# A change to a kernel

A Trainium2 kernel in raw Bass. Each change is traced through the code before it is run; then its result is given, and at the end why.

## The inputs

From the reference program:

~~~python
D_MODEL = 1024
BATCH = 1
SEQ = 256
DEPTH = 2
N_MIXERS = 2
N_GDN_LAYERS = (DEPTH + 1) // 2
N_SB_LAYERS = DEPTH // 2
GDN_HEAD_DIM = 128
GDN_QK_HEADS = D_MODEL // 128
GDN_V_HEADS = 2 * GDN_QK_HEADS
GDN_KEY_DIM = GDN_QK_HEADS * GDN_HEAD_DIM
GDN_VAL_DIM = GDN_V_HEADS * GDN_HEAD_DIM
GDN_CONV_K = 4
GDN_CONV_DIM = 2 * GDN_KEY_DIM + GDN_VAL_DIM
GDN_IN_DIM = GDN_CONV_DIM + GDN_VAL_DIM + 2 * GDN_V_HEADS
GDN_CHUNK = 64
SB_HEAD_DIM = 128
SB_HEADS = D_MODEL // SB_HEAD_DIM
SB_DIM = SB_HEADS * SB_HEAD_DIM
SB_BLOCK = 128
FF_DIM = 7 * D_MODEL // 2
N_EXPERTS = 8
TOP_K = 2
DEEPNORM_ALPHA = (2.0 * DEPTH) ** 0.25
DEEPNORM_BETA = (8.0 * DEPTH) ** -0.25
LN_EPS = 1e-5
RMS_EPS = 1e-6
kernel_name = 'hybrid_gdn_stickbreak_moe_deepnorm'
~~~

The reference program's inputs, by name, type and shape:

~~~text
x: float32 [1, 256, 1024]
gdn_w_in: float32 [1, 1024, 6176]
gdn_conv_w: float32 [1, 4, 4096]
gdn_a_log: float32 [1, 16]
gdn_dt_bias: float32 [1, 16]
gdn_norm_w: float32 [1, 128]
gdn_w_out: float32 [1, 2048, 1024]
sb_w_in: float32 [1, 1024, 3072]
sb_w_out: float32 [1, 1024, 1024]
ffn_w_gate: float32 [1, 1024, 3584]
ffn_w_up: float32 [1, 1024, 3584]
ffn_w_down: float32 [1, 3584, 1024]
moe_router: float32 [1, 1024, 8]
moe_w_gate: float32 [1, 8, 1024, 3584]
moe_w_up: float32 [1, 8, 1024, 3584]
moe_w_down: float32 [1, 8, 3584, 1024]
ln_g: float32 [2, 2, 1024]
ln_b: float32 [2, 2, 1024]
~~~

## The kernel

This version passes the check below. Parts that the changes do not touch are left out, as marked.

~~~python
from contextlib import ExitStack
import concourse.bass as bass
from concourse import mybir
ALU = mybir.AluOpType
ACT = mybir.ActivationFunctionType
AX_X = mybir.AxisListType.X
F32 = mybir.dt.float32
F32R = mybir.dt.float32r
I32 = mybir.dt.int32
ds = bass.ds
P = 128
SEQ = 256
NT = SEQ // P
D = 1024
KD = D // P
# ... lines 16 to 26 left out
NE = 8
TOPK = 2
SBH = 8
MAX_OVER = 3
ROUNDS = NE + MAX_OVER + 1
ALPHA = 4.0 ** 0.25
LN_EPS = 1e-5
RMS_EPS = 1e-6
SCALE = float(P) ** -0.5
# ... lines 36 to 66 left out
    def __init__(self, sem, names, lead=False):
        self.sem = sem
# ... lines 69 to 71 left out
    def after(self, name, turn=0):
        return turn * len(self.names) + self.names.index(name) + 1 + self.lead
def hybrid_trunk(nc, x, gdn_w_in, gdn_conv_w, gdn_a_log, gdn_dt_bias, gdn_norm_w, gdn_w_out,
                 sb_w_in, sb_w_out, ffn_w_gate, ffn_w_up, ffn_w_down,
                 moe_router, moe_w_gate, moe_w_up, moe_w_down, ln_g, ln_b, out):
    with ExitStack() as ctx:
        def sb(name, shape, dt=F32, where=ctx):
            return where.enter_context(nc.sbuf_tensor(name, shape, dt))
        def sem(name):
            return ctx.enter_context(nc.semaphore(name))
# ... lines 82 to 84 left out
        X = sb("X", [P, NT, D])
# ... lines 86 to 98 left out
        ps = ctx.enter_context(nc.psum_tensor("ps", [P, 8, 512], F32))
# ... lines 100 to 125 left out
        inv = X[:, 0, :].rearrange("p (i c) -> p i c", c=SUB)
        ttc = X[:, 1, :].rearrange("p (h c) -> p h c", c=SUB)
        later = zs[1][:].rearrange("p t n -> p (t n)")
        cacc_qk = later.rearrange("p (c m s) -> p c m s", c=2, s=SEQ)
        blocks = X[:, 1, :].rearrange("p (i j) -> p i j", j=SUB)
# ... lines 131 to 141 left out
        lnrow = sb("lnrow", [P, 2, D], F32, late)
# ... lines 143 to 146 left out
        Yh = sb("Yh", [P, D], F32R, late)
        Yl = sb("Yl", [P, D], F32R, late)
# ... lines 149 to 160 left out
        vs = sb("vs", [P, NT, D], F32, fs)
# ... lines 162 to 164 left out
        sb("unused", [P, 3 * D], F32, fs)
# ... lines 166 to 168 left out
        fm = ExitStack()
        sb("under_deep_units", [P, 2 * (DEEP - SPLIT), UNIT], F32, fm)
        rows_in = sb("rows_in", [P, D], F32, fm)
        hs1 = sb("hs1", [P, 1, 512], F32, fm)
        hTh1 = sb("hTh1", [P, 1, 4, P], F32R, fm)
        hTl1 = sb("hTl1", [P, 1, 4, P], F32R, fm)
        hTh2 = sb("hTh2", [P, 1, 4, P], F32R, fm)
        hTl2 = sb("hTl2", [P, 1, 4, P], F32R, fm)
        back = sb("back", [P, SEQ], F32R, fm)
        tokens = sb("tokens", [P, SEQ], F32, fm)
        rt = {n: sb("rt_" + n, [P, NT, NE], F32, fm) for n in
              ("lg", "eq1", "ca", "l2", "eq2", "c2", "mask", "past", "slot")}
        oh = sb("oh", [P, TOPK, NT, NE], F32, fm)
        ohs = sb("ohs", [P, TOPK, NT, NE], F32, fm)
        rs = {n: sb("rs_" + n, [P, NT, 1], F32, fm) for n in
              ("m1", "i1", "m2", "i2", "df", "ex", "sm")}
        ov = sb("ov", [P, NE], F32, fm)
        ovp = sb("ovp", [P, NE], F32, fm)
        base = sb("base", [P, NE], F32, fm)
        over_at = sb("over_at", [P, NE], F32, fm)
        before = sb("before", [P, NE, NE], F32, fm)
        ovb = sb("ovb", [P, NE, NE], F32, fm)
        ind = sb("ind", [P, MAX_OVER, NE], F32, fm)
        slots = sb("slots", [P, TOPK, NT], F32, fm)
        sloti = sb("sloti", [P, TOPK * NT], I32, fm)
        metas = sb("metas", [P, TOPK, NT, 2], F32, fm)
        meta = sb("meta", [P, ROUNDS, 2], F32, fm)
        lgT = hs1[0:NE, 0, 0:SEQ]
        far = sb("far", [P, NT], F32, fm)
        at0 = sb("at0", [P, NT], F32, fm)
# ... lines 199 to 204 stand in the diff
        raw_in = [sem(f"raw_in{i}") for i in range(RAW)]
        hi_done = sem("hi_done")
        first_hi = sem("first_hi")
        first_in = [sem(f"first_in{k}") for k in range(4)]
        lo_done = sem("lo_done")
        unit_used = sem("unit_used")
        zeroed, sent, meta_sent, meta_in, rows_sem = (sem(n) for n in ("zeroed", "sent", "meta_sent", "meta_in", "rows_sem"))
# ... lines 212 to 249 left out
        moe = {n: sem("moe_" + n) for n in names}
        v_copied, q_copied, k_copied = sem("v_copied"), sem("q_copied"), sem("k_copied")
        score_done, abs_done, decay_done, log_done, plus_done, plus_cut = (
            sem(n) for n in ("score_done", "abs_done", "decay_done", "log_done", "plus_done", "plus_cut"))
        later_done, capped, prob_done, prob_cut, mixed, mixed_hi, mixed_lo = (
            sem(n) for n in ("later_done", "capped", "prob_done", "prob_cut", "mixed", "mixed_hi", "mixed_lo"))
        R_pe = Stages(sem("R_pe"), ["lgT", "lg", "rk", "tot"])
        R_act = Stages(sem("R_act"), ["rwh", "ex"])
# ... lines 258 to 268 stand in the diff
            return w[ds(r0, 256), :].rearrange("(k p) n -> p k n", p=P)
        def split_slot(j):
            if U_FFN <= j < U_SBIN + 2:
                return (j + 1) % DEEP
            return j % DEEP if j >= U_MOE else j % SPLIT
        def unit_hi(j):
            s = split_slot(j)
            return w_hi[:, s, :] if s < SPLIT else w_hi_more[:, s - SPLIT, :]
# ... lines 277 to 289 left out
        def _(sp):
# ... lines 291 to 293 left out
            for t in range(NT):
                sp.dma_start(X[:, t], x[0, t * P:(t + 1) * P, :]).then_inc(x_in[t], 16)
# ... lines 296 to 298 left out
            for c, (kind, i) in enumerate(CHUNKS):
# ... lines 300 to 307 left out
                if c == 6:
                    sp.wait_ge(cst_step, CST)
                    for b in range(ROUNDS):
                        sp.dma_start(by_slot[b * P:(b + 1) * P, :].rearrange("p (a n) -> p a n", n=256),
                                     zeros[:].bitcast(F32).unsqueeze(1).broadcast_to([P, 4, 256])).then_inc(zeroed, 16)
                    sp.dma_start(meta_by_slot.rearrange("(p r) c -> p (r c)", r=ROUNDS),
                                 zeros[:, 0:2 * ROUNDS].bitcast(F32)).then_inc(zeroed, 16)
# ... lines 315 to 319 left out
            for t in range(NT):
                sp.dma_start(X[:, t], x[0, t * P:(t + 1) * P, :]).then_inc(x_back, 16)
# ... lines 322 to 335 left out
            def ffn(base, turn, wg, wu, wd):
                first_chunk(base, turn, wg, wu)
                with sp.Fori(0, FC - 1) as c:
# ... lines 339 to 341 left out
            for c, (part, i) in enumerate(SB_CHUNKS):
                for half in range(2):
                    load(U_SBIN + 2 * c + half, 0, cols(sb_w_in[0], half, part * D + 512 * i), 4)
# ... lines 345 to 349 left out
            def weights(e):
                return wg_all[ds(e * D, D), :], wu_all[ds(e * D, D), :], wd_all[ds(e * FF, FF), :]
            def slot_rows(r):
                sp.wait_ge(K_pe.sem, K_pe.after("x1", r - 1))
                sp.dma_start(rows_in[:], by_slot[ds(r * P, P), :]).then_inc(rows_sem, 16)
            def expert(r, e):
                wg, wu, wd = weights(e)
                first_chunk(U_MOE, FC * r, wg, wu)
                with sp.Fori(0, FC - 1) as c:
# ... lines 359 to 363 left out
            with sp.Fori(0, FC - 1) as c:
                chunk(U_MOE, 0, wg, wu, wd, c)
            sp.wait_ge(sent, 16 * TOPK * NT)
            slot_rows(1)
            sp.wait_ge(meta_sent, 16 * TOPK * NT)
            sp.dma_start(meta[:], meta_by_slot.rearrange("(r p) c -> p r c", p=P)).then_inc(meta_in, 16)
            last_down(U_MOE, 0, wd)
            with sp.Fori(1, NE) as e:
                expert(e, e)
            sp.wait_ge(R_dve.sem, R_dve.after("ni"))
            n = sp.value_load(idi[0:1, 0:1], min_val=NE, max_val=NE + MAX_OVER)
            with sp.If(n > NE):
                with sp.Fori(NE, n) as r:
                    e = sp.value_load(idi[0:1, ds(r - (NE - 1), 1)], min_val=0, max_val=NE - 1)
# ... lines 378 to 381 left out
            for t in range(NT):
                for half in range(2):
                    w = slice(half * 512, half * 512 + 512)
                    sp.wait_ge(ln_dve[3].sem, ln_dve[3].after(f"b{t}{half}"))
                    sp.dma_start(out[0, t * P:(t + 1) * P, w], X[:, t, w]).then_inc(out_done, 16)
            sp.wait_ge(out_done, 16 * 2 * NT)
        @block.gpsimd
        def _(pool):
# ... lines 390 to 406 left out
            cut(LE, [[1, P]], 0, -1, ALU.is_ge)
            cut(GT, [[-1, P]], 0, 1, ALU.is_gt)
            cut(LT, [[1, P]], 0, -1, ALU.is_gt)
            cut(NGE, [[-1, P]], 0, 1, ALU.is_ge)
# ... lines 411 to 417 left out
            for t, half in PASSES:
                for gr in (2 * half, 2 * half + 1):
                    nc.gpsimd.tensor_tensor(et[:, group(t, gr), :], LE.unsqueeze(1).broadcast_to([P, HPG, P]),
                                            g[:, t, HPG * gr:HPG * gr + HPG].unsqueeze(2).broadcast_to([P, HPG, P]),
                                            ALU.mult).then_inc(seg_done, 1)
            for p, (t, half) in enumerate(PASSES):
                for s, gr in enumerate((2 * half, 2 * half + 1)):
# ... lines 425 to 427 left out
                    nc.gpsimd.affine_select(out=e, in_=e, compare_op=ALU.is_ge, fill=0.0, base=0,
# ... lines 429 to 431 left out
                    nc.gpsimd.tensor_tensor(e, e, cc[:, t, HPG * gr:HPG * gr + HPG].unsqueeze(2).broadcast_to([P, HPG, P]),
                                            ALU.mult).then_inc(mask_done, 1)
            pool.wait_ge(packed, 4)
            for j in range(SUB - 1):
# ... lines 436 to 440 left out
                nc.gpsimd.tensor_tensor(tmp, blocks[:, j + 1:SUB, j:j + 1].broadcast_to([P, left, j + 1]),
                                        inv[:, j:j + 1, 0:j + 1].broadcast_to([P, left, j + 1]), ALU.mult)\
# ... lines 443 to 457 left out
            for i in range(4):
                zv = zs[i // 2][:, :, (i % 2) * 512:(i % 2) * 512 + 512].rearrange("p t (h d) -> p t h d", d=P)
                pool.wait_ge(z_done, i + 1)
                nc.gpsimd.tensor_tensor(zv, zv, nw[:].unsqueeze(1).unsqueeze(1).broadcast_to([P, NT, HPG, P]), ALU.mult)\
                  .then_inc(zn_done, 1)
            pool.wait_ge(zeroed, 16 * (ROUNDS + 1))
            pool.wait_ge(R_dve.sem, R_dve.after("si"))
            for k in range(TOPK):
                for t in range(NT):
                    at = bass.IndirectOffsetOnAxis(ap=sloti[:, k * NT + t:k * NT + t + 1], axis=0)
                    nc.gpsimd.indirect_dma_start(out=by_slot, out_offset=at, in_=X[:, t, :], in_offset=None)\
                      .then_inc(sent, 16)
            pool.wait_ge(R_dve.sem, R_dve.after("p2"))
            for k in range(TOPK):
                for t in range(NT):
                    at = bass.IndirectOffsetOnAxis(ap=sloti[:, k * NT + t:k * NT + t + 1], axis=0)
                    nc.gpsimd.indirect_dma_start(out=meta_by_slot, out_offset=at, in_=metas[:, k, t, :], in_offset=None)\
# ... lines 475 to 480 stand in the diff
            for S in (dense, moe):
                act.sem_inc(S["s"], 1)
                act.sem_inc(S["hh"], 1)
            def hi(j, turn=0):
                act.wait_ge(raw_sem(j), raw_count(j, turn))
                first = isinstance(turn, int) and turn == 0
                if j < U_FFN:
                    act.wait_ge(unit_used, units(j - SPLIT))
                elif j < U_FFN + 6 and first:
                    if j == U_FFN:
# ... lines 491 to 507 left out
                nc.scalar.activation(unit_hi(j), raw_slot(j), ACT.Copy).then_inc(hi_done, 1)
            def transposed(k, t, th, banks):
                for half in range(2):
                    act.wait_ge(xt_pe, 4 * k + 2 * t + half + 1)
                    nc.scalar.activation(th[:, 4 * half:4 * half + 4, t * P:(t + 1) * P],
                                         ps[:, banks[t] + half, :].rearrange("p (k s) -> p k s", s=P),
                                         ACT.Copy).then_inc(xt_hi, 1)
            def layer_norm(k, th=None, banks=None):
                nc.scalar.activation(warm[:, k], rw[:, 0, 0:1], ACT.Sqrt, scale=0.0)
                for t in range(NT):
                    act.wait_ge(ln_dve[k].sem, ln_dve[k].after(f"ag{t}"))
                    nc.scalar.activation(sdev[:, t], mv[:, t, 1:2], ACT.Sqrt, bias=LN_EPS).then_inc(ln_act[k].sem, 1)
                    if th is not None:
# ... lines 521 to 526 left out
            def first_tap(n):
# ... lines 528 to 539 left out
                for m in range(4):
                    last = nc.scalar.activation(cacc[:, m, :], ps[:, bank + m // 2, (m % 2) * SEQ:(m % 2 + 1) * SEQ], ACT.Copy,
# ... lines 542 to 572 left out
            for k in range(4):
                act.wait_ge(first_in[k], 16)
                nc.scalar.activation(unit_hi(0)[:, k * 512:k * 512 + 512], raw_slot(0)[:, k * 512:k * 512 + 512], ACT.Copy)\
# ... lines 576 to 579 left out
            nc.scalar.activation(bah[:], baw, ACT.Copy).then_inc(S_act.sem, 1)
# ... lines 581 to 620 left out
            nc.scalar.activation(rwh[:], rw[:], ACT.Copy).then_inc(R_act.sem, 1)
# ... lines 622 to 644 left out
            nc.scalar.activation(t11[bb, :, bb], t11[bb, :, 0:SUB], ACT.Copy).then_inc(t11_b, 1)
            act.wait_ge(x32_done, 1)
            nc.scalar.activation(y32[bb].rearrange("p h c -> p (h c)"), ps[bb, 4:6, :].rearrange("p b n -> p (b n)"), ACT.Copy,
# ... lines 648 to 651 left out
            nc.scalar.activation(tt[0:SUB, :, bb], ps[0:SUB, 4:6, :].rearrange("p b (h c) -> p (b h) c", c=SUB), ACT.Copy)\
# ... lines 653 to 655 left out
            nc.scalar.activation(t11[bb, :, 0:SUB], ps[bb, 4:6, :].rearrange("p b (h c) -> p (b h) c", c=SUB), ACT.Copy)\
# ... lines 657 to 659 left out
            def level64(src, dst, i, **kw):
                return nc.scalar.activation(dst, ps[src, 4 + i, :].rearrange("p (h c) -> p h c", c=64), ACT.Copy, **kw)
# ... lines 662 to 669 left out
            def w0_out(gr):
# ... lines 671 to 673 left out
                nc.scalar.activation(ab[:, gr % 2, 0], ps[:, 4 + gr, :], ACT.Copy).then_inc(w0s_done, 1)
            def state_out(gr):
                act.wait_ge(S_done, gr + 1)
                nc.scalar.activation(ab[:, gr % 2, 1], ps[:, 4 + gr, :], ACT.Copy).then_inc(Ss_done, 1)
            def q1_out(gr):
                act.wait_ge(QS_done, gr + 1)
                act.wait_ge(r_done, gr + 1)
                for h in range(HPG):
                    last = nc.scalar.activation(vh[:, gr, 1, h, :], ps[:, 2 + gr % 2, h * P:(h + 1) * P], ACT.Copy,
                                                scale=eg1[:, HPG * gr + h:HPG * gr + h + 1])
                last.then_inc(q1_done, 1)
            def w1_out(gr):
                act.wait_ge(w1_done, gr + 1)
                nc.scalar.activation(ab[:, gr % 2, 1], ps[:, 4 + gr, :], ACT.Copy).then_inc(w1s_done, 1)
            def out_squares(gr, t):
# ... lines 689 to 691 left out
                for h in range(HPG):
                    last = nc.scalar.activation(X[:, 0, h * P:(h + 1) * P], vh[:, gr, t, h, :], ACT.Square,
# ... lines 694 to 699 left out
            def out_hi(c):
# ... lines 701 to 703 left out
                nc.scalar.activation(oTh[:, c % 4].rearrange("p a b -> p (a b)"), ps[:, 2 + c % 2, :], ACT.Copy)\
# ... lines 705 to 762 left out
            def hidden(S, n, hTh, banks):
                act.wait_ge(S["t"], n + 2)
                nc.scalar.activation(hTh[:].rearrange("p t m d -> p t (m d)"), ps[:, banks, :], ACT.Copy).then_inc(S["hh"], 1)
            def ffn(base):
# ... lines 767 to 779 left out
                with act.Fori(1, FC - 2) as c:
# ... lines 781 to 794 left out
            def values(i):
                act.wait_ge(unit_used, units(U_SBIN + (11 if i else 1)))
                bank = 0 if i else 4
                nc.scalar.activation(vs[:, :, 512 * i:512 * i + 512], ps[:, bank:bank + 2, :], ACT.Copy).then_inc(v_copied, 1)
            def queries(i):
                act.wait_ge(unit_used, units(U_SBIN + (7 if i else 3)))
                bank = 6 if i else 0
                nc.scalar.activation(qTs[:, 4 * i:4 * i + 4, :].rearrange("p (b h) s -> p b (h s)", b=2), ps[:, bank:bank + 2, :],
                                     ACT.Copy, scale=SCALE).then_inc(q_copied, 1)
# ... lines 804 to 814 left out
            def mixed_high(p):
                act.wait_ge(mixed, p + 1)
                nc.scalar.activation(aTh[:, 2 * p:2 * p + 2, :].rearrange("p h s -> p (h s)"), ps[:, MIX_BANK[p], :], ACT.Copy)\
# ... lines 818 to 851 left out
            layer_norm(2, xTh, (2, 6))
            act.wait_ge(ln_dve[2].sem, ln_dve[2].after("b11"))
            load_ln(3)
            for k in range(1, 6):
                hi(U_MOE + k)
            def expert_rows(r):
                for half in range(2):
# ... lines 859 to 869 stand in the diff
                    hi(U_MOE + 3, turn)
                if before_silu:
                    before_silu()
                if not ahead:
                    hi(U_MOE + 4, turn)
                silu(moe, n, gate, hs1, slice(0, 1))
                for k in range(6 if ahead else 5, 8):
                    hi(U_MOE + k, turn)
                hidden(moe, n, hTh1, slice(1, 2))
            def last_chunk(n, gate, turn):
                for k in (2, 3, 4):
                    hi(U_MOE + k, turn)
                silu(moe, n, gate, hs1, slice(0, 1))
                hi(U_MOE + 5, turn)
                hidden(moe, n, hTh2, slice(1, 2))
                hi(U_MOE + 6, turn)
# ... lines 886 to 891 stand in the diff
                expert_rows(r + 1)
            expert_rows(0)
            act.wait_ge(R_dve.sem, R_dve.after("df"))
            nc.scalar.activation(rs["ex"][:], rs["df"][:], ACT.Exp).then_inc(R_act.sem, 1)
            round_(0, ahead=True)
# ... lines 897 to 910 stand in the diff
                nc.tensor.matmul(o, lh, rh, start=start, stop=False, skip_group_check=True)
                nc.tensor.matmul(o, lh, rl, start=False, stop=False, skip_group_check=True)
                return nc.tensor.matmul(o, ll, rh, start=False, stop=stop, skip_group_check=True)
            def stationary_high_first(j, bank, xh, xl):
                def at(m):
                    return ps[:, bank + m // 2, (m % 2) * SEQ:(m % 2 + 1) * SEQ]
                for k in range(4):
# ... lines 918 to 921 left out
                    for m in range(4):
                        w = unit_hi(j)[:, k * 512 + m * P:k * 512 + m * P + P]
                        nc.tensor.matmul(at(m), w, xh[:, 4 * j + k, :], start=j + k == 0 and m % 2 == 0, stop=False,
                                         skip_group_check=True)
                        nc.tensor.matmul(at(m), w, xl[:, 4 * j + k, :], start=False, stop=False, skip_group_check=True)
                pe.wait_ge(lo_done, units(j))
                for m in range(4):
                    for k in range(4):
                        last = nc.tensor.matmul(at(m), unit_lo(j)[:, k * 512 + m * P:k * 512 + m * P + P], xh[:, 4 * j + k, :],
# ... lines 931 to 970 left out
            def last_pair(j, turn, banks, lhs, stop, turned):
                pe.wait_ge(lo_done, units(j, turn))
                for t, bank in enumerate(banks):
                    for half in range(2):
                        for u in range(2):
                            if u == 1 and t == 0 and half == 0:
                                pe.wait_ge(lo_done, units(j + 1, turn))
                            for k in range(2):
                                w = slice(k * D + half * 512, k * D + half * 512 + 512)
# ... lines 980 to 988 left out
            def deep(j, turn, banks, lhs, start, stop, between=None):
                pe.wait_ge(lo_done, units(j, turn))
                for t, bank in enumerate(banks):
                    if between and t == 1:
                        between()
                    for half in range(2):
                        for k in range(2):
                            w = slice(k * D + half * 512, k * D + half * 512 + 512)
# ... lines 997 to 1000 left out
            def transpose_x(bank, t, half, sem, value):
                pe.wait_ge(sem, value)
                for k in range(4):
                    c = (4 * half + k) * P
                    last = nc.tensor.transpose(ps[:, bank, k * P:(k + 1) * P], X[:, t, c:c + P], IDENT)
# ... lines 1006 to 1143 left out
            def at(bank, rows, h, w):
# ... lines 1145 to 1147 left out
            for p in range(2):
                up, down = slice(64 * p, 64 * p + SUB), slice(64 * p + SUB, 64 * p + 64)
                for h in heads:
                    last = nc.tensor.matmul(at(4 + 2 * p, down, h, SUB), tt[up, h, down], t11[up, h, 0:SUB], start=True,
# ... lines 1152 to 1155 left out
            for p in range(2):
                up, down = slice(64 * p, 64 * p + SUB), slice(64 * p + SUB, 64 * p + 64)
                pe.wait_ge(y32_done, 2)
                for h in heads:
                    last = nc.tensor.matmul(at(4 + 2 * p, up, h, SUB), y32[down, h, :], ttc[down, h, :], start=True, stop=True,
# ... lines 1161 to 1165 left out
            for h in heads:
                last = nc.tensor.matmul(at(4, down, h, SUB), ttc[down, h, :], y32[down, h, :], start=True, stop=True,
# ... lines 1168 to 1175 left out
            for h in heads:
                last = nc.tensor.matmul(at(4, high, h, 64), tt[low, h, high], t11[low, h, :], start=True, stop=True,
# ... lines 1178 to 1181 left out
            for h in heads:
                if h % 8 == 0:
                    pe.wait_ge(y64_done, 4)
                last = nc.tensor.matmul(at(4, low, h, 64), t11[high, h, :], tt[high, h, high], start=True, stop=True,
# ... lines 1186 to 1288 left out
            def ffn(base):
# ... lines 1290 to 1316 left out
                with pe.Fori(1, FC - 2) as c:
# ... lines 1318 to 1412 left out
            pe.wait_ge(R_dve.sem, R_dve.after("rwl"))
# ... lines 1414 to 1421 left out
            pe.wait_ge(R_dve.sem, R_dve.after("lgT"))
# ... lines 1423 to 1427 left out
            pe.wait_ge(R_dve.sem, R_dve.after("mask"))
# ... lines 1429 to 1434 left out
            def expert_rows(r, half):
                for k in range(4):
                    c = (4 * half + k) * P
                    last = nc.tensor.transpose(ps[:, half, k * P:(k + 1) * P], rows_in[:, c:c + P], IDENT)
                last.then_inc(K_pe.sem, 1)
            def first_rows(half):
                for k in range(4):
                    c = (4 * half + k) * P
                    for t in range(NT):
# ... lines 1444 to 1452 stand in the diff
                        o = ps[:, 4 + 2 * t + half, :]
                        nc.tensor.matmul(o, back[:, t * P:(t + 1) * P], Yh[:, w], start=False, stop=False,
# ... lines 1455 to 1461 stand in the diff
                deep(j + half, turn, (2,), lambda t, k: (hTh[:, t, 2 * half + k, :], hTl[:, t, 2 * half + k, :]), False, False)
            def down_units(j, turn, n, hTh, hTl):
                pe.wait_ge(moe["hl"], n + 2)
                for half in range(2):
                    down_unit(j, turn, half, hTh, hTl)
            def round_(r, before_turn):
                pe.wait_ge(K_act.sem, K_act.after("h1", r))
                pe.wait_ge(K_dve.sem, K_dve.after("l1", r))
                n0 = FC * r
                for half in range(2):
                    wide(U_MOE + half, n0, half, (0,), xeh, xel)
                for half in range(2):
                    wide(U_MOE + 2 + half, n0, half, (1,), xeh, xel)
                before_turn()
                clear((2, 3))
                pe.wait_ge(moe["h"], n0 + 2)
                turned_hidden(moe, hs1, 1, (1,))
                def gate_up(n):
                    pe.wait_ge(moe["s"], n + 2)
                    for half in range(2):
                        wide(U_MOE + 4 + half, n, half, (0,), xeh, xel)
                    pe.wait_ge(moe["hl"], n + 2)
                    for half in range(2):
                        wide(U_MOE + 6 + half, n, half, (1,), xeh, xel)
                with pe.Fori(0, FC - 2) as c:
                    n = n0 + c
                    gate_up(n)
                    down_units(U_MOE + 8, n, n, hTh1, hTl1)
                    pe.wait_ge(moe["h"], n + 3)
                    turned_hidden(moe, hs1, 1, (1,))
                n = n0 + FC - 2
                gate_up(n)
                down_unit(U_MOE + 8, n, 0, hTh1, hTl1)
                pe.wait_ge(moe["h"], n + 3)
                turned_hidden(moe, hs1, 1, (1,))
                down_unit(U_MOE + 8, n, 1, hTh1, hTl1)
                pe.wait_ge(rows_sem, 16 * (r + 1))
                pe.wait_ge(moe["s"], n0 + FC + 1)
                expert_rows(r + 1, 0)
                pe.wait_ge(moe["hl"], n0 + FC + 1)
                expert_rows(r + 1, 1)
                down_units(U_MOE + 4, n0 + FC - 1, n0 + FC - 1, hTh2, hTl2)
            pe.wait_ge(R_dve.sem, R_dve.after("pick1"))
            for half in range(2):
                first_rows(half)
            round_(0, lambda: pe.wait_ge(R_dve.sem, R_dve.after("st")))
# ... lines 1508 to 1515 stand in the diff
            dve.sem_inc(lo_done, CREDIT)
            for S in (dense, moe):
                dve.sem_inc(S["h"], 1)
                dve.sem_inc(S["hl"], 1)
            def lo(j, turn=0):
                dve.wait_ge(hi_done, j + 6 * turn + 1)
                V.tensor_tensor(unit_lo(j), raw_slot(j), unit_hi(j).bitcast(F32),
# ... lines 1523 to 1525 left out
                v = (slice(None), slice(4 * half, 4 * half + 4), slice(t * P, (t + 1) * P))
                V.tensor_tensor(tl[v], ps[:, banks[t] + half, :].rearrange("p (k s) -> p k s", s=P),
                                th[v].bitcast(F32), ALU.subtract).then_inc(xt_lo, 1)
            def layer_norm(k, y_banks, y_unit, th=None, tl=None, banks=None):
                L, A = ln_dve[k], ln_act[k]
                def columns(h):
                    return slice(512 * h, 512 * h + 512)
# ... lines 1533 to 1546 stand in the diff
                    V.bn_stats(stats[:, t, h, :], X[:, t, columns(h)]).then_inc(L.sem, 1)
                def moments(t):
                    dve.wait_ge(L.sem, L.after(f"s{t}1"))
                    V.bn_aggr(mv[:, t, :], stats[:, t]).then_inc(L.sem, 1)
                def deviation_inverse(t):
                    dve.wait_ge(A.sem, A.after(f"sd{t}"))
                    V.reciprocal(rstd[:, t], sdev[:, t]).then_inc(L.sem, 1)
                def scaled(t, h):
                    V.scalar_tensor_tensor(out=X[:, t, columns(h)], in0=X[:, t, columns(h)], scalar=mv[:, t, 0:1],
                                           in1=lnrow[:, 0, columns(h)], op0=ALU.subtract, op1=ALU.mult).then_inc(L.sem, 1)
                    dve.wait_ge(L.sem, L.after(f"g{t}{h}"))
                    V.scalar_tensor_tensor(out=X[:, t, columns(h)], in0=X[:, t, columns(h)], scalar=rstd[:, t],
                                           in1=lnrow[:, 1, columns(h)], op0=ALU.mult, op1=ALU.add).then_inc(L.sem, 1)
# ... lines 1560 to 1569 left out
                if th is not None:
# ... lines 1571 to 1573 left out
                if th is not None:
# ... lines 1575 to 1580 left out
                if th is not None:
# ... lines 1582 to 1586 left out
            def convolve(n):
# ... lines 1588 to 1591 left out
                for s, j in ((1, 2), (2, 1), (3, 0)):
                    for m in range(4):
# ... lines 1594 to 1599 left out
                        V.scalar_tensor_tensor(out=cacc[:, m, s:], in0=src[:, 0:SEQ - s], scalar=w, in1=cacc[:, m, s:],
                                               op0=ALU.mult, op1=ALU.add).then_inc(conv_done, 1)
# ... lines 1602 to 1605 left out
            def denominators(half):
                dve.wait_ge(ksq_done, NT * (half + 1))
                k, v = slice(4 * half, 4 * half + 4), slice(8 * half, 8 * half + 8)
                V.tensor_scalar(den[:, :, v].rearrange("p t (h r) -> p t h r", r=2),
                                ssqk[:, :, k].unsqueeze(3).broadcast_to([P, NT, 4, 2]), RMS_EPS, None, ALU.add)\
                 .then_inc(den_done, 1)
                dve.wait_ge(den_done, 3 * half + 1)
                V.tensor_tensor(den[:, :, v], den[:, :, v], onepeb[:, :, v], ALU.mult).then_inc(den_done, 1)
# ... lines 1614 to 1619 left out
            def lower(p):
                t, half = PASSES[p]
                for s in range(2):
# ... lines 1623 to 1625 left out
                    V.tensor_tensor(by_pair(tt[:, gr, :]), by_pair(et[:, gr, :]),
                                    pairs(ps[:, 6 + p % 2, 2 * s * P:2 * (s + 1) * P]), ALU.mult).then_inc(lower_done, 1)
            def attention(p):
                t, half = PASSES[p]
                dve.wait_ge(kq_done, p + 1)
                for s in range(2):
                    gr = group(t, 2 * half + s)
                    V.tensor_tensor(by_pair(et[:, gr, :]), by_pair(et[:, gr, :]),
                                    pairs(ps[:, 4 + p, 2 * s * P:2 * (s + 1) * P]), ALU.mult).then_inc(attn_done, 1)
            def v_scaled(gr):
# ... lines 1636 to 1638 left out
                for t in range(NT):
                    V.tensor_tensor(by_pair(vh[:, gr, t]), by_pair(ps[:, bank + t, :].rearrange("p (h d) -> p h d", d=P)),
                                    sk[:, t, QPG * gr:QPG * gr + QPG].unsqueeze(2).unsqueeze(3)
                                    .broadcast_to([P, QPG, 2, P]), ALU.mult).then_inc(vh_done, 1)
# ... lines 1643 to 1658 left out
            V.tensor_tensor(xdt[:], ba[:, :, VH:2 * VH], dtb[:].unsqueeze(1).broadcast_to([P, NT, VH]), ALU.add)\
# ... lines 1660 to 1662 left out
            V.tensor_scalar(onepeb[:], onepeb[:], 1.0, None, ALU.add).then_inc(S_dve.sem, 1)
            dve.wait_ge(S_act.sem, S_act.after("ln"))
            V.scalar_tensor_tensor(out=xdt[:], in0=xdt[:], scalar=0.0, in1=lsp[:], op0=ALU.max, op1=ALU.add)\
             .then_inc(S_dve.sem, 1)
            dve.wait_ge(S_dve.sem, S_dve.after("sp"))
            V.scalar_tensor_tensor(out=g[:], in0=xdt[:], scalar=-1.0, in1=negA[:].unsqueeze(1).broadcast_to([P, NT, VH]),
                                   op0=ALU.mult, op1=ALU.mult).then_inc(S_dve.sem, 1)
# ... lines 1670 to 1678 left out
            V.tensor_scalar(neg1[:], eg1[:], -1.0, None, ALU.mult).then_inc(S_dve.sem, 1)
            dve.wait_ge(den_done, 6)
            V.tensor_tensor(kdec[:], kdec[:], cc[:, 0, :], ALU.mult).then_inc(S_dve.sem, 1)
# ... lines 1682 to 1710 left out
            V.tensor_tensor(rwl[:], rw[:], rwh[:].bitcast(F32), ALU.subtract).then_inc(R_dve.sem, 1)
# ... lines 1712 to 1720 left out
            V.tensor_scalar(qe[:].rearrange("p t (h r) -> p t h r", r=2), ssqq[:].unsqueeze(3).broadcast_to([P, NT, QK, 2]),
                            P * RMS_EPS, P * RMS_EPS * RMS_EPS, ALU.mult, ALU.add).then_inc(qe_done, 1)
            dd = slice(96, P)
            dve.wait_ge(x32_done, 2)
            V.tensor_scalar(y32[dd].rearrange("p h c -> p (h c)"), ps[dd, 6:8, :].rearrange("p b n -> p (b n)"), -1.0, None,
                            ALU.mult).then_inc(y32_done, 1)
# ... lines 1727 to 1742 left out
            def w0_scaled(gr):
# ... lines 1744 to 1746 left out
                V.tensor_tensor(ab[:, gr % 2, 1].rearrange("p (h d) -> p h d", d=P), main(gr),
                                kdec[:, HPG * gr:HPG * gr + HPG].unsqueeze(2).broadcast_to([P, HPG, P]), ALU.mult)\
# ... lines 1749 to 1752 left out
            def remainder(gr):
                dve.wait_ge(KS_done, gr + 1)
                for h in range(HPG):
                    last = V.scalar_tensor_tensor(out=ab[:, gr % 2, 0, h * P:(h + 1) * P], in0=ps[:, 4 + gr, h * P:(h + 1) * P],
                                                  scalar=neg1[:, HPG * gr + h:HPG * gr + h + 1], in1=vh[:, gr, 1, h, :],
                                                  op0=ALU.mult, op1=ALU.add)
                last.then_inc(r_done, 1)
            def second_out(gr):
                dve.wait_ge(AV_done, gr + 1)
                dve.wait_ge(q1_done, gr + 1)
                V.tensor_tensor(vh[:, gr, 1], vh[:, gr, 1], main(gr), ALU.add).then_inc(o1_done, 1)
            def variance(gr):
                v = slice(HPG * gr, HPG * gr + HPG)
                dve.wait_ge(sqo_done, 2 * gr + 2)
                V.scalar_tensor_tensor(out=var[:, :, v], in0=ssqo[:, :, v], scalar=1.0 / P, in1=qe[:, :, v], op0=ALU.mult,
                                       op1=ALU.add).then_inc(var_done, 1)
            def gated_out(gr):
# ... lines 1770 to 1774 left out
                for h in range(HPG):
                    for t in range(NT):
                        n = HPG * gr + h
                        o = vh[:, gr, t, h, :]
                        last = V.scalar_tensor_tensor(out=o, in0=o, scalar=rsn[:, t, n:n + 1],
                                                      in1=zs[n // 8][:, t, n % 8 * P:n % 8 * P + P], op0=ALU.mult, op1=ALU.mult)
# ... lines 1781 to 1832 left out
            def hidden(S, n, up, hs, banks):
                dve.wait_ge(unit_used, up)
                dve.wait_ge(S["s"], n + 2)
                V.tensor_tensor(hs[:], hs[:], ps[:, banks, :], ALU.mult).then_inc(S["h"], 1)
# ... lines 1837 to 1840 left out
            def ffn(base):
# ... lines 1842 to 1854 left out
                with dve.Fori(1, FC - 2) as c:
# ... lines 1856 to 1872 left out
            def softplus(p):
                dve.wait_ge(log_done, p + 1)
                V.scalar_tensor_tensor(out=pair(p), in0=pair_banks(p), scalar=0.0, in1=pair(p), op0=ALU.max, op1=ALU.add)\
                 .then_inc(plus_done, 1)
                dve.wait_ge(plus_done, p + 1)
                V.tensor_tensor(diagonal(p), diagonal(p), for_diag, ALU.mult).then_inc(plus_cut, 1)
# ... lines 1879 to 1881 left out
            def weights(p):
                dve.wait_ge(prob_done, p + 1)
                V.tensor_tensor(diagonal(p), diagonal(p), for_diag, ALU.mult).then_inc(prob_cut, 1)
# ... lines 1885 to 1926 left out
            def step(name, ins):
                ins.then_inc(R_dve.sem, 1)
                dve.wait_ge(R_dve.sem, R_dve.after(name))
# ... lines 1930 to 1932 left out
            step("z", V.memset(ids[:], 0.0))
            step("bf", V.tensor_tensor(before[:], first.unsqueeze(1).broadcast_to([P, NE, NE]),
                                       first.unsqueeze(2).broadcast_to([P, NE, NE]), ALU.is_lt))
            step("ba", V.tensor_scalar(base[:], first, -float(P), float(P * (NE - 1)), ALU.mult, ALU.add))
            dve.wait_ge(R_pe.sem, R_pe.after("lgT"))
            step("lgT", V.tensor_copy(lgT, ps[0:NE, 0, 0:SEQ]))
            idx = iota[:, 0:NE].unsqueeze(1).broadcast_to([P, NT, NE])
            dve.wait_ge(R_pe.sem, R_pe.after("lg"))
            step("lg", V.tensor_copy(rt["lg"][:].rearrange("p t e -> p (t e)"), ps[:, 1, 0:NT * NE]))
            for k, (lg, m, eq, ca, i_, rest) in enumerate((("lg", "m1", "eq1", "ca", "i1", "l2"),
                                                           ("l2", "m2", "eq2", "c2", "i2", None))):
                step(m, V.tensor_reduce(rs[m][:], rt[lg][:], AX_X, ALU.max))
                step(eq, V.tensor_tensor(rt[eq][:], rt[lg][:], experts(rs[m][:]), ALU.is_ge))
                step(ca, V.scalar_tensor_tensor(out=rt[ca][:], in0=rt[eq][:], scalar=-99.0, in1=idx, op0=ALU.mult,
                                                op1=ALU.add))
                step(i_, V.tensor_reduce(rs[i_][:], rt[ca][:], AX_X, ALU.min))
                step(f"oh{k + 1}", V.tensor_tensor(oh[:, k], rt[ca][:], experts(rs[i_][:]), ALU.is_equal))
                if rest:
                    step(rest, V.scalar_tensor_tensor(out=rt[rest][:], in0=oh[:, k], scalar=-3.0e38, in1=rt[lg][:],
                                                      op0=ALU.mult, op1=ALU.add))
            step("mask", V.tensor_tensor(rt["mask"][:], oh[:, 0], oh[:, 1], ALU.add))
# ... lines 1954 to 1956 left out
            step("far", V.tensor_scalar(far[:], rt["mask"][:, :, 0], -4.0 * SEQ, 4.0 * SEQ, ALU.mult, ALU.add))
            dve.wait_ge(R_pe.sem, R_pe.after("rk"))
            step("at0", V.tensor_tensor(at0[:], far[:], rank[:, :, 0], ALU.add))
            for t in range(NT):
                step(f"pick{t}", V.tensor_scalar(pick[:, t, :], iota[:], at0[:, t:t + 1], None, ALU.is_equal))
            step("df", V.tensor_tensor(rs["df"][:], rs["m2"][:], rs["m1"][:], ALU.subtract))
# ... lines 1963 to 1968 left out
            step("ov", V.tensor_scalar(ov[:], ps[:, 3, 0:NE], float(P), None, ALU.is_gt))
            step("ovb", V.tensor_tensor(ovb[:], before[:], ov[:].unsqueeze(1).broadcast_to([P, NE, NE]), ALU.mult))
            step("ovp", V.tensor_reduce(ovp[:], ovb[:], AX_X, ALU.add))
            step("oa", V.scalar_tensor_tensor(out=over_at[:], in0=ovp[:], scalar=float(P), in1=base[:], op0=ALU.mult,
                                              op1=ALU.add))
            step("pa", V.scalar_tensor_tensor(out=rt["past"][:], in0=rank, scalar=float(P), in1=each(over_at[:]),
                                              op0=ALU.is_ge, op1=ALU.mult))
            step("st", V.scalar_tensor_tensor(out=rt["slot"][:], in0=idx, scalar=float(P), in1=rank, op0=ALU.mult,
                                              op1=ALU.add))
            step("ss", V.tensor_tensor(rt["slot"][:], rt["slot"][:], rt["past"][:], ALU.add))
            step("os", V.tensor_tensor(ohs[:], oh[:], rt["slot"][:].unsqueeze(1).broadcast_to([P, TOPK, NT, NE]), ALU.mult))
            step("sl", V.tensor_reduce(slots[:], ohs[:], AX_X, ALU.add))
            step("si", V.tensor_copy(sloti[:], slots[:].rearrange("p k t -> p (k t)")))
            def gates():
                for k in range(TOPK):
                    step(f"td{k}", V.tensor_copy(metas[:, k, :, 1], tokid[:]))
                dve.wait_ge(R_act.sem, R_act.after("ex"))
                step("sm", V.tensor_scalar(rs["sm"][:], rs["ex"][:], 1.0, None, ALU.add))
                step("p1", V.reciprocal(metas[:, 0, :, 0:1], rs["sm"][:]))
                step("p2", V.tensor_tensor(metas[:, 1, :, 0:1], rs["ex"][:], metas[:, 0, :, 0:1], ALU.mult))
                def by_extra(v):
                    return v.unsqueeze(1).broadcast_to([P, MAX_OVER, NE])
                step("in", V.tensor_tensor(ind[:], by_extra(ovp[:]), iota[:, 0:MAX_OVER].unsqueeze(2)
                                           .broadcast_to([P, MAX_OVER, NE]), ALU.is_equal))
                step("im", V.tensor_tensor(ind[:], ind[:], by_extra(ov[:]), ALU.mult))
                step("pi", V.tensor_tensor(ind[:], ind[:], by_extra(first), ALU.mult))
                step("ii", V.tensor_reduce(ids[:, 1:1 + MAX_OVER], ind[:], AX_X, ALU.add))
# ... lines 1996 to 2006 stand in the diff
            def chunk(n, up, turn, before_hidden=None, ahead=False):
                if not ahead:
                    lo(U_MOE + 2, turn)
                    lo(U_MOE + 3, turn)
                if before_hidden:
                    before_hidden()
                if not ahead:
# ... lines 2014 to 2027 left out
            def round_(r, before_hidden=None, ahead=False):
                chunk(FC * r, units(U_MOE + 3, FC * r), FC * r, None if ahead else before_hidden, ahead)
                if ahead:
                    before_hidden()
                with dve.Fori(1, FC - 1) as c:
                    chunk(FC * r + c, units(U_MOE + 1, FC * r + c), FC * r + c)
                last_chunk(FC * r + FC - 1, units(U_MOE + 1, FC * r + FC - 1), FC * r + FC - 1)
                expert_rows(r + 1)
            lo(U_MOE + 5)
            round_(0, gates, ahead=True)
            dve.wait_ge(meta_in, 16)
# ... lines 2039 to 2045 stand in the diff
        "ffn_w_gate", "ffn_w_up", "ffn_w_down", "moe_router", "moe_w_gate", "moe_w_up", "moe_w_down", "ln_g", "ln_b"]
def kernel(**inputs):
    import numpy as np
    import concourse.bacc as bacc
    from concourse.bass_utils import run_bass_kernel_spmd
    nc = bacc.Bacc("TRN2", target_bir_lowering=False, num_devices=1)
    arrays, args = {}, []
# ... lines 2053 to 2056 left out
    args.append(nc.dram_tensor("out_0", (1, SEQ, D), F32, kind="ExternalOutput").ap())
# ... lines 2058 to 2060 left out
~~~

## The check

Each version is built for the chip and then run in the instruction-level simulator with its race detector on. The run must end, and the outputs must be finite and agree with the reference within bounds. A version can fail by a data race, a semaphore race, a deadlock, NaN or inf, wrong values, a read of memory that it has not written, or a refusal by the build. The simulator fills memory that was never written with NaN and refuses most reads of bytes that still belong to an earlier tile.

## Change 1, to the kernel above

~~~diff
--- before.py
+++ after.py
@@ -199,6 +199,10 @@
         pick = sb("pick", [P, NT, P], F32, fm)
         ids = sb("ids", [P, 4], F32, fm)
         idi = sb("idi", [P, 4], I32, fm)
+        limit = sb("limit", [P, 1], F32, fm)
+        backs = sb("backs", [P, TOPK * NT], F32, fm)
+        backi = sb("backi", [P, TOPK * NT], I32, fm)
+        Y = sb("Y", [P, D], F32, fm)
         fm.close()
         by_slot = nc.dram_tensor("by_slot", (ROUNDS * P, D), F32, kind="Internal").ap()
         meta_by_slot = nc.dram_tensor("meta_by_slot", (ROUNDS * P, 2), F32, kind="Internal").ap()
@@ -258,11 +262,12 @@
         R_dve = Stages(sem("R_dve"), ["rwl", "z", "bf", "ba", "lgT", "lg", "m1", "eq1", "ca", "i1", "oh1", "l2",
                                       "m2", "eq2", "c2", "i2", "oh2", "mask", "far", "at0", "pick0", "pick1", "df", "ov", "ovb",
                                       "ovp", "oa", "pa", "st", "ss", "os", "sl", "si", "td0", "td1", "sm", "p1", "p2",
-                                      "in", "im", "pi", "ii", "no", "nc", "ni"])
+                                      "in", "im", "pi", "ii", "no", "nc", "ni", "lm", "bm", "bx", "bi"])
         K_pe = Stages(sem("K_pe"), ["x0", "x1"])
         K_act = Stages(sem("K_act"), ["h0", "h1"])
         K_dve = Stages(sem("K_dve"), ["l0", "l1"])
         back_done, yh_done, yl_done, scattered = sem("back_done"), sem("yh_done"), sem("yl_done"), sem("scattered")
+        y_sent, y_landed, y_got, x_scaled, x_summed = (sem(n) for n in ("y_sent", "y_landed", "y_got", "x_scaled", "x_summed"))
         def cols(w, half, c0):
             return w[half * 512:(half + 1) * 512, ds(c0, 512)].rearrange("(k p) n -> p k n", p=P)
         def rows(w, r0):
@@ -475,6 +480,22 @@
                       .then_inc(meta_sent, 16)
             nc.gpsimd.iota(tokens[:], pattern=[[1, SEQ]], base=1, channel_multiplier=0,
                            allow_small_or_imprecise_dtypes=True).then_inc(tokens_done, 1)
+            pool.wait_ge(sent, 16 * TOPK * NT)
+            pool.wait_ge(K_pe.sem, K_pe.after("x1", 0))
+            pool.wait_ge(R_dve.sem, R_dve.after("bi"))
+            pool.wait_ge(y_landed, ROUNDS - 1)
+            for t in range(NT):
+                nc.gpsimd.tensor_scalar(X[:, t, :], X[:, t, :], ALPHA, None, ALU.mult).then_inc(x_scaled, 1)
+            pool.wait_ge(x_scaled, NT)
+            for k in range(TOPK):
+                for t in range(NT):
+                    at = bass.IndirectOffsetOnAxis(ap=backi[:, k * NT + t:k * NT + t + 1], axis=0)
+                    if k + t:
+                        pool.wait_ge(x_summed, k * NT + t)
+                    nc.gpsimd.indirect_dma_start(out=Y[:], out_offset=None, in_=by_slot, in_offset=at)\
+                      .then_inc(y_got, 16)
+                    pool.wait_ge(y_got, 16 * (k * NT + t + 1))
+                    nc.gpsimd.tensor_tensor(X[:, t, :], X[:, t, :], Y[:], ALU.add).then_inc(x_summed, 1)
         @block.scalar
         def _(act):
             act.sem_inc(hi_done, 1)
@@ -859,11 +880,14 @@
                     act.wait_ge(K_pe.sem, K_pe.after(f"x{half}", r))
                     nc.scalar.activation(xeh[:, 4 * half:4 * half + 4, :].rearrange("p k s -> p (k s)"), ps[:, half, :],
                                          ACT.Copy).then_inc(K_act.sem, 1)
-            def output_hi(r):
-                act.wait_ge(scattered, r + 1)
+            def output(r, final=False):
                 act.wait_ge(unit_used, units(U_MOE + 5, FC * r + FC - 1))
-                nc.scalar.activation(Yh[:], ps[:, 2:4, :].rearrange("p b n -> p (b n)"), ACT.Copy,
+                nc.scalar.activation(Yh[:] if final else Y[:], ps[:, 2:4, :].rearrange("p b n -> p (b n)"), ACT.Copy,
                                      scale=meta[:, ds(r, 1), 0:1].rearrange("p a b -> p (a b)")).then_inc(yh_done, 1)
+            def output_sent(r):
+                output(r)
+                act.wait_ge(yh_done, r + 1)
+                act.dma_start(by_slot[ds(r * P, P), :], Y[:]).then_inc(y_sent, 16)
             def chunk(n, gate, turn, before_silu=None, ahead=False):
                 if not ahead:
                     hi(U_MOE + 2, turn)
@@ -886,6 +910,9 @@
                 hi(U_MOE + 7, turn)
             def round_(r, before_silu=None, ahead=False):
                 chunk(FC * r, units(U_MOE + 1, FC * r), FC * r, before_silu, ahead)
+                if before_silu:
+                    act.wait_ge(y_sent, r * 16)
+                    act.sem_inc(y_landed, 1)
                 with act.Fori(1, FC - 1) as c:
                     chunk(FC * r + c, units(U_MOE - 1, FC * r + c), FC * r + c)
                 last_chunk(FC * r + FC - 1, units(U_MOE - 1, FC * r + FC - 1), FC * r + FC - 1)
@@ -897,14 +924,15 @@
             act.wait_ge(meta_in, 16)
             act.wait_ge(R_dve.sem, R_dve.after("ni"))
             n = act.value_load(idi[0:1, 0:1], min_val=NE, max_val=NE + MAX_OVER)
+            with act.Fori(n, ROUNDS):
+                act.sem_inc(y_landed, 1)
             with act.Fori(1, n) as r:
-                round_(r, lambda: output_hi(r - 1))
-            output_hi(n - 1)
+                round_(r, lambda: output_sent(r - 1))
+            output(n - 1, True)
             layer_norm(3)
         @block.tensor
         def _(pe):
             pe.sem_inc(unit_used, CREDIT)
-            pe.sem_inc(scattered, 1)
             for S in (dense, moe):
                 pe.sem_inc(S["t"], 1)
             def split3(o, lh, ll, rh, rl, start, stop):
@@ -1444,9 +1472,9 @@
                         last = nc.tensor.matmul(ps[:, half, k * P:(k + 1) * P], X[:, t, c:c + P], pick[:, t, :], start=t == 0,
                                                 stop=t == NT - 1)
                 last.then_inc(K_pe.sem, 1)
-            def scatter(r, final=False):
-                pe.wait_ge(back_done, r + 1)
-                pe.wait_ge(yl_done, r + 1)
+            def scatter():
+                pe.wait_ge(back_done, 1)
+                pe.wait_ge(yl_done, 1)
                 for t in range(NT):
                     for half in range(2):
                         w = slice(half * 512, half * 512 + 512)
@@ -1455,7 +1483,7 @@
                                          skip_group_check=True)
                         last = nc.tensor.matmul(o, back[:, t * P:(t + 1) * P], Yl[:, w], start=False, stop=False,
                                                 skip_group_check=True)
-                        if final and t + half < 2:
+                        if t + half < 2:
                             last.then_inc(y_last, 1)
                 last.then_inc(scattered, 1)
             def down_unit(j, turn, half, hTh, hTl):
@@ -1508,8 +1536,8 @@
             pe.wait_ge(R_dve.sem, R_dve.after("ni"))
             n = pe.value_load(idi[0:1, 0:1], min_val=NE, max_val=NE + MAX_OVER)
             with pe.Fori(1, n) as r:
-                round_(r, lambda: scatter(r - 1))
-            scatter(n - 1, True)
+                round_(r, lambda: pe.wait_ge(yh_done, r))
+            scatter()
         @block.vector
         def _(dve):
             V = nc.vector
@@ -1533,14 +1561,16 @@
                 def residual(t, h):
                     if t + h == 2:
                         if y_unit is None:
-                            dve.wait_ge(scattered, n + 1)
+                            dve.wait_ge(scattered, 1)
                         else:
                             dve.wait_ge(unit_used, units(y_unit))
                     elif y_unit is None:
                         dve.wait_ge(y_last, 2 * t + h + 1)
                     else:
                         dve.wait_ge(y_done, 3 * k + 2 * t + h + 1)
-                    V.scalar_tensor_tensor(out=X[:, t, columns(h)], in0=X[:, t, columns(h)], scalar=ALPHA,
+                    if y_unit is None and t + h == 0:
+                        dve.wait_ge(x_summed, TOPK * NT)
+                    V.scalar_tensor_tensor(out=X[:, t, columns(h)], in0=X[:, t, columns(h)], scalar=1.0 if y_unit is None else ALPHA,
                                            in1=ps[:, y_banks[t] + h, :], op0=ALU.mult, op1=ALU.add).then_inc(L.sem, 1)
                 def statistics(t, h):
                     dve.wait_ge(L.sem, L.after(f"r{t}{h}"))
@@ -1996,11 +2026,15 @@
                 step("no", V.tensor_reduce(ids[:, 0:1], ov[:], AX_X, ALU.add))
                 step("nc", V.tensor_scalar(ids[:, 0:1], ids[:, 0:1], float(NE), None, ALU.add))
                 step("ni", V.tensor_copy(idi[:], ids[:]))
+                step("lm", V.tensor_scalar(limit[:], ids[:, 0:1], float(P), -float(P), ALU.mult, ALU.add))
+                step("bm", V.tensor_scalar(backs[:], slots[:].rearrange("p k t -> p (k t)"), limit[:], float(P * (ROUNDS - 1)),
+                                           ALU.is_ge, ALU.mult))
+                step("bx", V.tensor_tensor(backs[:], backs[:], slots[:].rearrange("p k t -> p (k t)"), ALU.max))
+                step("bi", V.tensor_copy(backi[:], backs[:]))
             def output_lo(r):
-                dve.wait_ge(scattered, r + 1)
                 V.tensor_scalar(back[:], tokens[:], meta[:, ds(r, 1), 1:2].rearrange("p a b -> p (a b)"), None,
                                 ALU.is_equal).then_inc(back_done, 1)
-                dve.wait_ge(yh_done, r + 1)
+                dve.wait_ge(yh_done, n)
                 V.scalar_tensor_tensor(out=Yl[:], in0=ps[:, 2:4, :].rearrange("p b n -> p (b n)"),
                                        scalar=meta[:, ds(r, 1), 0:1].rearrange("p a b -> p (a b)"), in1=Yh[:].bitcast(F32),
                                        op0=ALU.mult, op1=ALU.subtract).then_inc(yl_done, 1)
@@ -2039,7 +2073,7 @@
             dve.wait_ge(tokens_done, 1)
             n = dve.value_load(idi[0:1, 0:1], min_val=NE, max_val=NE + MAX_OVER)
             with dve.Fori(1, n) as r:
-                round_(r, lambda: output_lo(r - 1))
+                round_(r)
             output_lo(n - 1)
             layer_norm(3, (4, 6), None)
 _INS = ["x", "gdn_w_in", "gdn_conv_w", "gdn_a_log", "gdn_dt_bias", "gdn_norm_w", "gdn_w_out", "sb_w_in", "sb_w_out",
~~~

### Trace

1. Diff inventory.
   - New SBUF in `fm`: `limit`, `backs`, `backi`, `Y` (4096 bytes per partition).
   - Stages `lm, bm, bx, bi` are appended to `R_dve`. New semaphores: `y_sent, y_landed, y_got, x_scaled, x_summed`.
   - Pool: scales X, then runs four gathers from `by_slot` into Y and four adds into X.
   - Scalar: `output` and `output_sent` replace `output_hi`, with a DMA from Y to `by_slot`. `y_landed` is raised once per round r≥1 and in `Fori(n, ROUNDS)`. The last output goes to Yh.
   - Tensor: the credit on `scattered` is gone; one `scatter()` stands at the end; `before_turn` waits on `yh_done`.
   - Vector: layer norm 3 waits for `x_summed` and uses scalar 1.0; four index steps are new; `output_lo` runs once.

2. Space. The growth is Y plus 36 bytes before padding. `fm` is a stack laid over regions of other scopes, with some allocations left out, so the total cannot be formed. The last `fm` names move no earlier name, since the four stand after `idi`. Y is first written in round 1, long after the attention phase whose `vs` stands in `fs`. Which live tensor, if any, ends above is on omitted lines; stack order gives no overlap with `late`.

3. Do the indices select the right rows? Take n=8. `limit` = 8·128−128 = 896. A slot of 300 gives `is_ge` 0, and max(0, 300) = 300. A slot of 900 gives 1·128·11 = 1408, and max is 1408. Take n=11: `limit` = 1280, and a slot of 1300 becomes 1408. The largest real slot is 11·128−1 = 1407, so row 1408 is in block 11 and no token is sent there. The SP loop zeroes all 12 blocks (`for b in range(ROUNDS)`), and Pool waits for `zeroed` at 16·13. Row 1408 is therefore written and zero. `ids[:, 0:1]` is reduced on all 128 partitions, so `limit` exists everywhere. The values are small integers, exact in the fp32 that the Trainium skill gives for VectorE.

4. Are the contributions complete? Blocks 0 to n−2 come back by gather, already scaled by the gate in `meta[:, r, 0]`. Block n−1 remains in PSUM banks 2 and 3 and goes through `back`, Yh and Yl into banks 4 to 7. Tokens of block n−1 gather the zero row, so nothing is counted twice. X becomes ALPHA·X plus the gathered rows, and the norm uses `1.0 if y_unit is None`. ALPHA is applied once.

5. Stage counts. After "ni" the DVE issues lm, bm, bx, bi in the same order as the names, and each `step` waits for its own. Earlier names keep their positions. Pool's wait for "bi" is met only by the last step.

6. `y_landed` by hand. n=8: `Fori(8, 12)` gives 4; rounds 1 to 7 give 7; total 11 = ROUNDS−1. n=11: 1 plus 10 = 11. The first loop has at least one trip, as n≤11. Pool can pass only when round n−1 has seen `y_sent` ≥ 16(n−1), that is after every sent block landed. Only ScalarE's queue increments it. Would a register start overwrite n? The code shows `Fori` with a register end, never a register start; the returned loop variable is separate elsewhere, and nothing printed shows n being changed.

7. Y reuse. Round 1: `output_sent(0)` writes Y, waits `yh_done` ≥ 1, sends it; after the chunk, `wait_ge(y_sent, 16)`. Round 2 writes Y after that wait. The middle round 5 waits 80 before round 6 writes. In the last round, n−1, the wait is 16(n−1). One DMA is in flight per wait, so partial counts of two DMAs cannot mix, which is the hazard the Trainium skill's page "DMA: Bandwidth & Descriptors" describes for a shared semaphore. The final output writes Yh, not Y, so Pool's gathers have Y alone.

8. `by_slot` in DRAM. Can the write of block 0 meet Pool's scatters? SP waits `sent` at 64 before `slot_rows(1)`; PE waits `rows_sem` 16 before `expert_rows(1)`; ScalarE waits K_pe before its copies in `expert_rows(1)`; only then is round 1's output sent. Closed. For block r−1 the read into `rows_in` completed before its round started, and its write comes after. The in-flight SP read in round r is of block r+1, disjoint. Gathers beside SP reads are only reads.

9. X on Pool. Readers of X: the scatters (`sent` 64), and `first_rows`, whose two increments make K_pe 2 = `after("x1", 0)`; matmuls complete in order, so older transposes are done too. DVE's layer norm 2 writes precede "bi". The first tensor op is SBUF to SBUF, legal for GpSimd. `x_scaled` ≥ 2 stands before the adds. Gather 0 lands (`y_got` 16), the add gives `x_summed` 1; gather 1 waits 1; gather 3 waits 3, lands at 64; final `x_summed` is 4 = TOPK·NT. DVE waits for 4 before residual (0,0), and the other residuals follow on its queue.

10. PSUM banks 2 and 3. PE in round r waits `yh_done` ≥ r before `clear((2, 3))`; the r-th increment is output(r−1), the only reader in those rounds. In round 1 that is 1, at n−1 it is n−1. Does this hang? ScalarE reaches the output after `hi` of units 2 and 3, which PE needs before `before_turn`; the output itself waits only for units of the preceding round. No cycle.

11. The tail. ScalarE's last output makes `yh_done` n; DVE waits for n before reading the banks and Yh, so the two engines do not meet in a bank. The name `n` in `output_lo` is the value loaded before the call. `back` and Yl are written once, raising `back_done` and `yl_done` to 1; `scatter` waits for 1 and 1. It raises `y_last` for (0,0), (0,1), (1,0), giving 3, matching waits 1, 2, 3; (1,1) waits `scattered` 1, and the credit is gone, so that wait is real. The scatter still adds with `start=False`; the first clearing of banks 4 to 7 is on omitted lines that the change leaves alone, and the scatter into these banks now occurs once rather than n times.

12. Removed waits. DVE no longer waits on `scattered` each round; that wait guarded `back` and Yl, now single writes. `tokens_done` and `meta_in` remain before `output_lo`.

13. Forecast. No fault follows from the printed lines. The riskiest new access is Pool's gather into Y and from `by_slot`, which `pool.wait_ge(y_landed, ROUNDS - 1)` closes together with ScalarE's `wait_ge(y_sent, r * 16)`. The remaining doubt lies in the register loop start and the unseen space total. A pass is expected.

Verdict before the run: it passes the check (chance of passing: 83 in 100).

### Result

The version passed the check.

## Why change 1 passed

A near version was refused by the build:

~~~text
negative_wait: it waits on a semaphore against a negative constant, or a register that may be negative, for which a chip waits for ever: leave such a wait out: ['Activation_tmp_1798', 'Activation_tmp_1977']
loaded_wait: it waits on a semaphore against a value that is loaded from memory and that nothing bounds; a chip waits for ever on a negative one: load it with value_load(min_val=, max_val=), which asserts them, or wait against max(value, 0): ['Activation_tmp_1798', 'Activation_tmp_1977']
~~~

From that version to this one:

~~~diff
--- before.py
+++ after.py
@@ -268,5 +268,5 @@
         K_dve = Stages(sem("K_dve"), ["l0", "l1"])
         back_done, yh_done, yl_done, scattered = sem("back_done"), sem("yh_done"), sem("yl_done"), sem("scattered")
-        y_sent, y_got, x_scaled, x_summed = (sem(n) for n in ("y_sent", "y_got", "x_scaled", "x_summed"))
+        y_sent, y_landed, y_got, x_scaled, x_summed = (sem(n) for n in ("y_sent", "y_landed", "y_got", "x_scaled", "x_summed"))
         def cols(w, half, c0):
             return w[half * 512:(half + 1) * 512, ds(c0, 512)].rearrange("(k p) n -> p k n", p=P)
@@ -484,5 +484,5 @@
             pool.wait_ge(K_pe.sem, K_pe.after("x1", 0))
             pool.wait_ge(R_dve.sem, R_dve.after("bi"))
-            pool.wait_ge(y_sent, 16 * ROUNDS)
+            pool.wait_ge(y_landed, ROUNDS - 1)
             for t in range(NT):
                 nc.gpsimd.tensor_scalar(X[:, t, :], X[:, t, :], ALPHA, None, ALU.mult).then_inc(x_scaled, 1)
@@ -500,5 +500,4 @@
         def _(act):
             act.sem_inc(hi_done, 1)
-            act.sem_inc(y_sent, 16)
             for S in (dense, moe):
                 act.sem_inc(S["s"], 1)
@@ -883,5 +882,4 @@
                                          ACT.Copy).then_inc(K_act.sem, 1)
             def output(r, final=False):
-                act.wait_ge(y_sent, r * 16 - n * 16 + 16 * (ROUNDS + 1))
                 act.wait_ge(unit_used, units(U_MOE + 5, FC * r + FC - 1))
                 nc.scalar.activation(Yh[:] if final else Y[:], ps[:, 2:4, :].rearrange("p b n -> p (b n)"), ACT.Copy,
@@ -913,4 +911,7 @@
             def round_(r, before_silu=None, ahead=False):
                 chunk(FC * r, units(U_MOE + 1, FC * r), FC * r, before_silu, ahead)
+                if before_silu:
+                    act.wait_ge(y_sent, r * 16)
+                    act.sem_inc(y_landed, 1)
                 with act.Fori(1, FC - 1) as c:
                     chunk(FC * r + c, units(U_MOE - 1, FC * r + c), FC * r + c)
@@ -925,5 +926,5 @@
             n = act.value_load(idi[0:1, 0:1], min_val=NE, max_val=NE + MAX_OVER)
             with act.Fori(n, ROUNDS):
-                act.sem_inc(y_sent, 16)
+                act.sem_inc(y_landed, 1)
             with act.Fori(1, n) as r:
                 round_(r, lambda: output_sent(r - 1))
~~~

The likeliest break is the reuse of `Y` while its DMA to `by_slot` still reads it, and Pool gathering before the last block has landed. `act.wait_ge(y_sent, r * 16)` in `round_` stands between one `output_sent` and the next; `act.sem_inc(y_landed, 1)` behind it and the padding of `Fori(n, ROUNDS)` bring the count to ROUNDS−1 = 11 for every n from 8 to 11, which Pool awaits.

The near version padded `y_sent` itself, so its wait needed the value `r * 16 - n * 16 + 16 * (ROUNDS + 1)`, a difference of a round index and a loaded n. The build refused two ScalarE instructions, likely the wait in the looped output and the one in the final output, under `negative_wait` and `loaded_wait`. By hand the value is at least 0 − 176 + 208 = 32, so the true values are positive; the refusal says only that it may be negative and that nothing bounds it, although n was loaded with `min_val` and `max_val`.

The rule comes from the message: a semaphore wait must have a value shown not to be negative. In this version r starts at 1, the value of the `y_sent` wait, `r * 16`, subtracts nothing, and `if before_silu` leaves the wait out of round 0. DVE's `wait_ge(yh_done, n)` takes n directly, bounded below by NE = 8.

The trace in hindsight. The forecast was right. Steps 6 and 7 decided it: the 11 increments of `y_landed` at n=8 and n=11, and the `y_sent` waits of 16, 80 and 16(n−1), recount correctly. No step asked whether a register-valued wait such as `r * 16` or `n` could be negative, the check on which the near version fell. Step 2 (space total) and step 11 (first clearing of banks 4 to 7) rested on left-out lines; step 6 left the register start of `Fori(n, ROUNDS)` on absence of evidence. The pass settles these for the build and the simulator; a chip run is not run.

To carry over. Where a change makes a semaphore wait's value depend on registers, check that it is built from a bounded loop index or load without a subtraction that could be taken as negative, besides counting the increments for the smallest and largest trip counts.
